# A change to a kernel

A Trainium2 kernel in raw Bass. Each change is traced through the code before it is run; then its result is given, and at the end why.

## The inputs

From the reference program:

~~~python
D_MODEL = 1024
BATCH = 1
SEQ = 256
DEPTH = 2
CHUNK = 64
N_EVEN = (DEPTH + 1) // 2
N_ODD = DEPTH // 2
EPS = 1e-6
NEG_INF = -1e30
HEAD_DIM = 64
A_HEADS = 8
A_KV_HEADS = 2
A_GROUP = A_HEADS // A_KV_HEADS
A_WINDOW = 128
A_WIN_CHUNKS = A_WINDOW // CHUNK
B_HEADS = 8
B_LEFT_CHUNKS = 8
B_MAX_REL = 256
A_Q_W = A_HEADS * HEAD_DIM
A_KV_W = A_KV_HEADS * HEAD_DIM
B_W = B_HEADS * HEAD_DIM
IN_W = A_Q_W + 2 * A_KV_W + 3 * B_W
IN_SPLITS = [A_Q_W, A_Q_W + A_KV_W, A_Q_W + 2 * A_KV_W, A_Q_W + 2 * A_KV_W + B_W, A_Q_W + 2 * A_KV_W + 2 * B_W]
MIX_W = A_Q_W + B_W
C_HEADS = 16
C_Q_LORA = 384
C_KV_LORA = 256
C_NOPE = 64
C_ROPE = 32
C_QK = C_NOPE + C_ROPE
C_V = 64
ROPE_THETA = 10000.0
Q_BLOCK = 128
D_FF = 2816
N_EXPERTS = 8
TOP_K = 2
EXPERT_FF = 3584
kernel_name = "hybrid_chunk_causal_swa_u2_mla_moe"
~~~

The reference program's inputs, by name, type and shape:

~~~text
x: float32 [1, 256, 1024]
ev_attn_norm: float32 [1, 1024]
ev_w_in: float32 [1, 1024, 2304]
ev_a_q_norm: float32 [1, 64]
ev_a_k_norm: float32 [1, 64]
ev_a_sinks: float32 [1, 8]
ev_b_q_norm: float32 [1, 64]
ev_b_k_norm: float32 [1, 64]
ev_b_rel_bias: float32 [1, 8, 513]
ev_w_out: float32 [1, 1024, 1024]
ev_ffn_norm: float32 [1, 1024]
ev_w_gate: float32 [1, 1024, 2816]
ev_w_up: float32 [1, 1024, 2816]
ev_w_down: float32 [1, 2816, 1024]
od_attn_norm: float32 [1, 1024]
od_w_dq: float32 [1, 1024, 384]
od_q_a_norm: float32 [1, 384]
od_w_uq: float32 [1, 384, 1536]
od_w_dkv: float32 [1, 1024, 288]
od_kv_a_norm: float32 [1, 256]
od_w_ukv: float32 [1, 256, 2048]
od_q_norm: float32 [1, 96]
od_k_norm: float32 [1, 96]
od_w_o: float32 [1, 1024, 1024]
od_ffn_norm: float32 [1, 1024]
od_router: float32 [1, 1024, 8]
od_e_gate: float32 [1, 8, 1024, 3584]
od_e_up: float32 [1, 8, 1024, 3584]
od_e_down: float32 [1, 8, 3584, 1024]
~~~

## The kernel

This version passes the check below. Parts that the changes do not touch are left out, as marked.

~~~python
from contextlib import ExitStack
import numpy as np
import concourse.bass as bass
from concourse import mybir
ALU = mybir.AluOpType
ACT = mybir.ActivationFunctionType
AX = mybir.AxisListType
F32 = mybir.dt.float32
F32R = mybir.dt.float32r
I32 = mybir.dt.int32
U32 = mybir.dt.uint32
P = 128
D = 1024
KD = D // P
SEQ = 256
TB = SEQ // P
CHUNK = 64
# ... lines 18 to 20 left out
A_HEADS, A_KV, B_HEADS = 8, 2, 8
IN_W = 2304
MAX_REL = 256
C_HEADS, C_NOPE, C_ROPE, C_V = 16, 64, 32, 64
C_QK = C_NOPE + C_ROPE
# ... lines 26 to 32 left out
NW = 512
# ... lines 34 to 40 left out
HEADS0 = A_HEADS + B_HEADS
HEADS = HEADS0 + C_HEADS
KBUFS = 4
LANES = 128 + 256
CHUNKS = (2, 2, 2, 1)
# ... lines 46 to 49 left out
G_FWD = {0: 0, 1: KD, 2: 2 * KD, 3: 3 * KD}
# ... lines 51 to 55 left out
def gain_rows(inputs):
# ... lines 57 to 63 left out
    for row, name in ((G_CQ, "od_q_norm"), (G_CK, "od_k_norm")):
        g[row, 0:C_NOPE] = inputs[name][0, 0:C_NOPE]
    return g
def constants():
# ... lines 68 to 71 left out
    for b, at, keys in ((0, 0, P), (1, P, 2 * P)):
        q = (b * P + np.arange(P))[:, None]
        k = np.arange(keys)[None, :]
        qc, kc = q // CHUNK, k // CHUNK
        c[:, C_DIST + at:C_DIST + at + keys] = np.where((kc <= qc) & (kc >= qc - 1), -np.abs(q - k), NEG)
        c[:, C_MASK + at:C_MASK + at + keys] = np.where(kc <= qc, 0.0, NEG)
# ... lines 78 to 86 left out
def plan(w):
    pieces, quarters = [], []
    def add(stage, src, nk, n, place, kind="", c=0):
        per = 2 if n <= NW else 1
        first = len(quarters)
        for k in range(0, nk, per):
            quarters.append((len(pieces), k, min(per, nk - k)))
        pieces.append(dict(stage=stage, src=src, nk=nk, n=n, place=place, kind=kind, c=c, per=per,
                           q0=first, q1=len(quarters)))
# ... lines 96 to 113 left out
    small += [("uq", cols(w["w_uq"], j * NW, NW), Q_LORA // P, NW) for j in range(3)]
# ... lines 115 to 119 left out
    return pieces, quarters
# ... lines 121 to 132 left out
def trunk(nc, a, out):
# ... lines 134 to 137 left out
    pieces, quarters = plan(weights)
# ... lines 139 to 144 left out
    for p in pieces:
        p["turn"] = uses[p["place"]]
        uses[p["place"]] += 1
    stage_pieces = lambda s: [n for n, p in enumerate(pieces) if p["stage"] == s]
    with ExitStack() as ctx:
# ... lines 150 to 169 left out
        gq = sb("gq", [P, C_QK])
        gk = sb("gk", [P, C_QK])
        sinks = sb("sinks", [P, A_HEADS])
        eps = sb("eps", [P, 1])
        ss = sb("ss", [P, 68])
        rt = sb("rt", [P, 68])
        rinv = sb("rinv", [P, 68])
        nmax = sb("nmax", [P, 2, 4])
        mx = sb("mx", [P, 2, 2])
        esum = sb("esum", [P, 2, 4])
        den = sb("den", [P, 2, 2])
        kr = sb("kr", [P, TB, C_ROPE])
        ident = cst[:, C_ID:C_ID + P]
        NORM = 66
        scratch = ring[:, 5:7, :].rearrange("p a b -> p (a b)")
        proj = scratch[:, 0:TB * IN_W].rearrange("p (t n) -> p t n", t=TB)
        kv = scratch[:, 0:4096].rearrange("p (t n) -> p t n", t=TB)
        qc = scratch[:, 4096:7168].rearrange("p (t n) -> p t n", t=TB)
        kbuf = scratch[:, 7168:7168 + KBUFS * TB * C_QK].rearrange("p (b t n) -> p b t n", b=KBUFS, t=TB)
        hf = h[:, :, :].rearrange("p t n -> p (t n)")
        gsf = gs[:, :, :].rearrange("p t n -> p (t n)")
        acf = act_t[:, :, :].rearrange("p t n -> p (t n)")
        qkT = hf[:, 0:1024].rearrange("p (b n) -> p b n", b=2)
        sc = [hf[:, 1024:1024 + LANES], hf[:, 1024 + LANES:1024 + 2 * LANES], acf[:, 0:LANES]]
        pn = gsf[:, 0:2 * LANES].rearrange("p (b n) -> p b n", b=2)
        pT = y[:, 0:2 * LANES].rearrange("p (b n) -> p b n", b=2)
        turned_k = acf[:, 0:TB * C_ROPE].rearrange("p (t n) -> p t n", t=TB)
        turned_q = acf.rearrange("p (t h n) -> p t h n", t=TB, h=C_HEADS)
        rope_q, rope_k = (y[:, c:c + 2 * TB * C_ROPE].rearrange("p (t n) -> p t n", t=TB)
                          for c in (TB * Q_LORA, TB * Q_LORA + 2 * TB * C_ROPE))
        bias0 = scratch[:, 4608:4608 + B_HEADS * P].rearrange("p (h n) -> p h n", h=B_HEADS)
        bias1 = scratch[:, 5632:5632 + 2 * B_HEADS * P].rearrange("p (h n) -> p h n", h=B_HEADS)
        lat = y[:, 0:TB * Q_LORA].rearrange("p (t n) -> p t n", t=TB)
        lkv = gsf[:, 0:TB * (KV_LORA + C_ROPE)].rearrange("p (t n) -> p t n", t=TB)
        bank = [ctx.enter_context(nc.psum_tensor(f"bank{i}", [P, NW], F32)) for i in range(8)]
        arrived = [sem(f"arrived{i}") for i in range(RING)]
        first_arrived = [sem(f"first_arrived{j}") for j in range(4)]
        hi_ready = sem("hi_ready")
        lo_ready = sem("lo_ready")
        quarter_used = sem("quarter_used")
        x_loaded = [sem("x_loaded_0"), sem("x_loaded_1")]
        consts_loaded = sem("consts_loaded")
        tables_loaded = sem("tables_loaded")
        rows_loaded = sem("rows_loaded")
        gains_loaded = sem("gains_loaded")
        ones_set = sem("ones_set")
        eps_set = sem("eps_set")
        gains_turned = sem("gains_turned")
# ... lines 218 to 227 left out
        copied_dve = sem("copied_dve")
        x_added = sem("x_added")
        squared = sem("squared")
        head_ss = sem("head_ss")
        head_sqrt = sem("head_sqrt")
        head_rinv = sem("head_rinv")
        queries_ready = sem("queries_ready")
# ... lines 235 to 262 left out
        lin = []
        na = nd = 0
        for s in ("in", "out", "dq", "dkv", "uq", "ukv", "o"):
            for j, n in enumerate(stage_pieces(s)):
                add = s in ("out", "o")
                na, nd = na + (not add), nd + (not add)
                lin.append(dict(stage=s, piece=n, j=j, n=pieces[n]["n"], add=add, na=na, nd=nd))
        dest = {"in": lambda t, j, n: proj[:, t, j * NW:j * NW + n], "dq": lambda t, j, n: lat[:, t, :],
                "dkv": lambda t, j, n: lkv[:, t, :], "uq": lambda t, j, n: qc[:, t, j * NW:j * NW + n],
                "ukv": lambda t, j, n: kv[:, t, j * NW:j * NW + n]}
        stage_lin = lambda s: [(i, c) for i, c in enumerate(lin) if c["stage"] == s]
        def sources(g):
# ... lines 275 to 279 left out
            if g < HEADS0:
# ... lines 281 to 284 left out
            c = g - HEADS0
            return (lambda t: qc[:, t, c * C_QK:(c + 1) * C_QK],
                    lambda t: kbuf[:, g % KBUFS, t, :],
                    lambda t: kv[:, t, c * 128 + C_NOPE:(c + 1) * 128], C_QK)
        def o_place(dst, g):
            m = g % HEADS0
# ... lines 291 to 348 left out
        FACTOR = {"in": (NORM, rinv_ready, 1), "dq": (NORM, rinv_ready, 3), "dkv": (NORM, rinv_ready, 3),
                  "uq": (2, lat_rinv, 1), "ukv": (64, lat_rinv, 2)}
# ... lines 351 to 353 left out
        def _(sp):
            sp.dma_start(cst[:, 0:C_DIST], const[:, 0:C_DIST]).then_inc(consts_loaded, 16)
            for half in range(2):
# ... lines 357 to 359 left out
                for j in (2 * half, 2 * half + 1):
                    sp.dma_start(ring[:, 0, j * QUARTER:(j + 1) * QUARTER].rearrange("p (k n) -> p k n", k=2),
                                 pieces[0]["src"][:, 2 * j:2 * j + 2, :]).then_inc(first_arrived[j], 16)
            for n, p in enumerate(pieces):
# ... lines 364 to 366 left out
                before = [m for m in range(n) if pieces[m]["place"] == p["place"]]
                if before:
                    sp.wait_ge(lo_ready, pieces[before[-1]]["q1"])
                if p["stage"] == "ffn" and p["place"] >= 5 and all(pieces[m]["stage"] != "ffn" for m in before):
                    sp.wait_ge(pv_done, HEADS0)
                dst = ring[:, p["place"], 0:p["nk"] * p["n"]].rearrange("p (k n) -> p k n", k=p["nk"])
                sp.dma_start(dst, p["src"]).then_inc(arrived[p["place"]], 16)
            def load(e, i, kind, c, part):
                at = sum(CHUNKS[:c]) * NW
                rows = D // CHUNKS[c]
                if kind == "down":
                    src = a["od_e_down"][0, bass.ds(e, 1), at + part * NW:at + (part + 1) * NW, :].rearrange(
                        "o (k p) n -> p (o k) n", p=P)
                else:
                    src = a["od_e_" + kind][0, bass.ds(e, 1), part * rows:(part + 1) * rows,
                                            at:at + CHUNKS[c] * NW].rearrange("o (k p) n -> p (o k) n", p=P)
                dst = ring[:, i % RING, :].rearrange("p (k n) -> p k n", k=src.shape[1])
                sp.dma_start(dst, src).then_inc(arrived[i % RING], 16)
            for i, (kind, c, part) in enumerate(order):
                if i < RING:
                    before = [m for m in range(len(pieces)) if pieces[m]["place"] == i]
                    sp.wait_ge(lo_ready, pieces[before[-1]]["q1"])
# ... lines 389 to 414 left out
        def experts_pe(pe, three, turn_norm):
# ... lines 416 to 450 left out
            def quarter(s, q):
# ... lines 452 to 454 left out
                for m in range(2):
                    wh, wl = (at[place_of(q)][:, 4 * m:4 * m + 4, :] for at in (e_hi_at, e_lo_at))
# ... lines 457 to 504 left out
        def _(pe):
            normed = {stage_pieces(s)[0]: n for n, s in enumerate(("in", "ffn", "dq"))}
# ... lines 507 to 510 left out
            def product(q, dst, s_hi, s_lo):
                n, k0, kn = quarters[q]
                p = pieces[n]
# ... lines 514 to 516 left out
                for k in range(k0, k0 + kn):
                    for t in range(TB):
                        for o in range(0, p["n"], NW):
                            m = min(NW, p["n"] - o)
                            at = (k - k0) * p["n"] + o
                            mm = three(dst(t, o // NW)[:, 0:m], s_hi(k, t), s_lo(k, t),
                                       w_hi[:, q % SPLITS, at:at + m], w_lo[:, q % SPLITS, at:at + m],
# ... lines 524 to 526 left out
            def flags(p, k):
                if p["kind"] != "down":
                    return k == 0, k == p["nk"] - 1
                lastc = max(x["c"] for x in pieces if x["kind"] == "down")
# ... lines 531 to 533 left out
            def turn_norm(n):
                for b in range(4):
# ... lines 536 to 539 left out
                    for kk in range(2):
                        for t in range(TB):
                            k = 2 * b + kk
                            at = kk * SEQ + t * P
                            mm = pe.transpose(bank[b][:, at:at + P], xres[:, t, k * P:(k + 1) * P], ident)
                    mm.then_inc(hT_turned, 1)
            def projection(stage, s_hi, s_lo):
                for i, c in stage_lin(stage):
                    if i >= 2:
                        prev = lin[i - 2]
                        pe.wait_ge(copied_act, prev["na"])
                        pe.wait_ge(copied_dve, prev["nd"])
                    p = pieces[c["piece"]]
                    for q in range(p["q0"], p["q1"]):
                        product(q, lambda t, half: bank[4 + 2 * (i % 2) + t], s_hi, s_lo)
            def attention(g0, g1):
                for i in range(g0, g1 + 5):
                    if i < g1:
# ... lines 558 to 560 left out
                        if i >= HEADS0:
                            pe.wait_ge(k_ready, i - HEADS0 + 1)
# ... lines 563 to 566 left out
                    if g0 <= j < g1:
# ... lines 568 to 577 left out
                    if g0 <= j < g1:
# ... lines 579 to 584 left out
                    if g0 <= j < g1:
# ... lines 586 to 593 left out
            def ffn():
                chunks = max(pieces[n]["c"] for n in stage_pieces("ffn")) + 1
                width = [min(NW, D_FF - c * NW) for c in range(chunks)]
                def turn(c):
                    pe.wait_ge(hidden_ready, c + 1)
                    for b in range(width[c] // P):
                        for t in range(TB):
                            at = (b % 2) * SEQ + t * P
                            mm = pe.transpose(bank[2 * (c % 2) + b // 2][:, at:at + P],
                                              act_t[:, t, b * P:(b + 1) * P], ident)
                    mm.then_inc(hidden_turned, 1)
                for n in stage_pieces("ffn"):
                    p = pieces[n]
# ... lines 607 to 616 left out
                    for q in range(p["q0"], p["q1"]):
# ... lines 618 to 628 left out
            pe.wait_ge(queries_ready, 1)
            attention(0, HEADS0)
            pe.wait_ge(o_lo, HEADS0)
            projection("out", sT(hT_hi), sT(hT_lo))
            turn_norm(1)
            ffn()
            turn_norm(2)
            projection("dq", sT(hT_hi), sT(hT_lo))
            projection("dkv", sT(hT_hi), sT(hT_lo))
            pe.wait_ge(copied_act, lin[stage_lin("dkv")[-1][0]]["na"])
            pe.wait_ge(copied_dve, lin[stage_lin("dkv")[-1][0]]["nd"])
            for k in range(5):
                for t in range(TB):
                    src = lat[:, t, k * P:(k + 1) * P] if k < 3 else lkv[:, t, (k - 3) * P:(k - 2) * P]
                    mm = pe.transpose(bank[k // 2][:, (k % 2) * SEQ + t * P:(k % 2) * SEQ + (t + 1) * P],
                                      src, ident)
            mm.then_inc(lat_turned, 1)
            pe.wait_ge(lat_lo, 5)
# ... lines 647 to 653 stand in the diff
            experts_pe(pe, three, turn_norm)
        def eights(ap):
            return ap.rearrange("p (a n) -> p a n", a=8)
        def experts_act(act, norm):
            act.wait_ge(gain_row_loaded, 32)
            act.activation(aT_hi[:, 0, 0:KD * N_EXP], router, ACT.Copy)\
               .then_inc(e_once, 1)
            norm(3)
            act.activation(rt[:, 0:1], eps[:, 0:1], ACT.Exp)
            act.wait_ge(h_ready, 1)
            act.dma_start(h_rows.rearrange("(t p) d -> p t d", p=P), h[:, :, :]).then_inc(h_stored, 16)
            act.wait_ge(mask_ready, 1)
            act.activation(route[:, 13, 0:TB], route[:, 12, 0:TB], ACT.Exp).then_inc(e_once, 1)
            act.wait_ge(route_ready, 1)
            over = act.value_load(ids[0:1, 3:4], min_val=0, max_val=OVER)
            slots = over + N_EXP
            act.wait_ge(idx_ready, 1)
            act.activation(gate_cur, gate_next, ACT.Copy).then_inc(gate_taken, 1)
# ... lines 672 to 677 left out
            act.activation(rt[:, 1:2], eps[:, 0:1], ACT.Silu)
# ... lines 679 to 686 left out
            with act.Fori(0, slots) as s:
# ... lines 688 to 700 left out
                for i, (kind, c, part) in enumerate(order):
# ... lines 702 to 706 left out
                    if kind == "gate" and whole:
# ... lines 708 to 710 left out
                        for m in range(CHUNKS[c]):
                            o = act.activation(gsf[:, m * NW:(m + 1) * NW], bank[m][:, :], ACT.Silu)
# ... lines 713 to 720 left out
                for half in range(2):
                    o = act.activation(ye[:, half * NW:(half + 1) * NW], bank[4 + half][:, :], ACT.Copy,
                                       scale=gate_cur)
# ... lines 724 to 728 left out
        def _(act):
# ... lines 730 to 735 left out
            def split_to(q1):
                while split[0] < min(q1, NQ):
                    q = split[0]
                    n, k0, kn = quarters[q]
                    p = pieces[n]
                    if n == 0:
                        act.wait_ge(first_arrived[q], 16)
                    elif k0 == 0:
                        act.wait_ge(arrived[p["place"]], 16 * (p["turn"] + 1))
                    if q >= SPLITS:
                        act.wait_ge(quarter_used, q - SPLITS + 1)
                    m = kn * p["n"]
                    at = k0 * p["n"]
                    act.activation(w_hi[:, q % SPLITS, 0:m], ring[:, p["place"], at:at + m], ACT.Copy)\
                       .then_inc(hi_ready, 1)
                    split[0] += 1
            def load_rows():
# ... lines 753 to 757 left out
                act.dma_start(gq[:, :], a["od_q_norm"].to_broadcast([P, C_QK])).then_inc(rows_loaded, 16)
                act.dma_start(gk[:, :], a["od_k_norm"].to_broadcast([P, C_QK])).then_inc(rows_loaded, 16)
            def norm(n):
                if n == 0:
                    act.dma_start(g_rows[:, :], a["gains"]).then_inc(gains_loaded, 16)
                    act.wait_ge(eps_set, 1)
                    act.activation(rt[:, 0:1], eps[:, 0:1], ACT.Sqrt)
                    split_to(1)
                    act.wait_ge(gain_cols_ready, 1)
                for k in range(KD):
                    if n == 0 and k % 2 == 0 and k:
                        split_to(k // 2 + 1)
                    if k % 2 == 0:
                        act.wait_ge(hT_turned, 4 * n + k // 2 + 1)
                    act.activation(hT_hi[:, k, :], bank[k // 2][:, (k % 2) * SEQ:(k % 2 + 1) * SEQ], ACT.Copy,
                                   scale=g_cols[:, G_FWD[n] + k:G_FWD[n] + k + 1]).then_inc(hT_hi_ready, 1)
# ... lines 774 to 780 left out
                for t in range(TB):
                    sq = act.activation(h[:, t, :], xres[:, t, :], ACT.Square, accum_out=ss[:, NORM + t:NORM + t + 1])
                link(sq)
                act.activation(rt[:, NORM:NORM + TB], ss[:, NORM:NORM + TB], ACT.Sqrt, bias=eps[:, 0:1],
                               scale=1.0 / D).then_inc(norm_sqrt, 1)
            def projection(stage, then=None):
                for i, c in stage_lin(stage):
                    p = pieces[c["piece"]]
                    for q in range(p["q0"], p["q1"]):
                        split_to(q + LEAD)
                    if not c["add"]:
                        act.wait_ge(quarter_used, p["q1"])
                        scale = 1.0
                        if stage in FACTOR:
                            col, ready, n = FACTOR[stage]
                            act.wait_ge(ready, n)
                            scale = rinv[:, col:col + 1]
                        act.activation(dest[stage](0, c["j"], c["n"]), bank[4 + 2 * (i % 2)][:, 0:c["n"]],
                                       ACT.Copy, scale=scale).then_inc(copied_act, 1)
                    if then is not None:
                        then(c["j"], lin[i])
            def attention(g0, g1):
                act.wait_ge(rows_loaded, 48)
                for i in range(g0, g1 + 5):
                    if i < g1:
                        w = sources(i)[3]
                        q_col, k_col = ((G_AQ, G_AK) if i < A_HEADS else (G_BQ, G_BK) if i < HEADS0
                                        else (G_CQ, G_CK))
                        act.wait_ge(qk_turned, i + 1)
                        for at, col in ((0, q_col), (SEQ, k_col)):
# ... lines 811 to 816 stand in the diff
                        b = j % 2
                        act.activation(sc[j % 3][:, 0:P], sc[j % 3][:, 0:P], ACT.Exp, bias=nmax[:, b, 0:1],
                                       accum_out=esum[:, b, 0:1])
                        e = act.activation(sc[j % 3][:, P:LANES], sc[j % 3][:, P:LANES], ACT.Exp, bias=nmax[:, b, 1:2],
                                           accum_out=esum[:, b, 1:2])
                        if j < A_HEADS:
                            e = act.activation(esum[:, b, 2:4], nmax[:, b, 0:2], ACT.Exp,
                                               bias=sinks[:, j:j + 1])
                        e.then_inc(exp_ready, 1)
                    j = i - 4
                    if g0 <= j < g1:
                        act.wait_ge(p_turned, j + 1)
                        act.activation(pT[:, j % 2, :], bank[4 + j % 2][:, 0:LANES], ACT.Copy)\
                           .then_inc(pT_ready, 1)
                    j = i - 5
# ... lines 832 to 837 stand in the diff
                    c = p["c"]
                    if p["kind"] == "down" and p["q1"] == pieces[stage_pieces("ffn")[-1]]["q1"]:
                        turned(c)
                    for q in range(p["q0"], p["q1"]):
                        split_to(q + LEAD)
                    if p["kind"] == "gate":
                        act.wait_ge(quarter_used, p["q1"])
                        act.wait_ge(rinv_ready, 2)
                        for t in range(TB):
                            s = act.activation(gs[:, t, 0:p["n"]], bank[gate_bank(c) + t][:, 0:p["n"]], ACT.Silu,
                                               scale=rinv[:, NORM + t:NORM + t + 1])
                        s.then_inc(silu_ready, 1)
                    if p["kind"] == "up" and c == 0 or p["kind"] == "down" and c < ffn_chunks - 2:
                        turned(c if p["kind"] == "up" else c + 1)
            ffn_chunks = (D_FF + NW - 1) // NW
            def turned(c):
                act.wait_ge(hidden_turned, c + 1)
                for m in range(min(NW, D_FF - c * NW) // (2 * P)):
# ... lines 856 to 859 left out
            def in_squares(j, chunk):
                if j in (1, 3):
                    act.wait_ge(copied_act, chunk["na"])
                    act.wait_ge(copied_dve, chunk["nd"])
                if j == 1:
                    for t in range(TB):
                        act.activation(hf[:, 640 * t:640 * t + 640], proj[:, t, 0:A_V], ACT.Square)\
                           .then_inc(squared, 1)
                if j == 2:
                    act.wait_ge(head_ss, 1)
                    act.activation(rt[:, 0:20], ss[:, 0:20], ACT.Sqrt, bias=eps[:, 0:1], scale=1.0 / HD)\
                       .then_inc(head_sqrt, 1)
                if j == 3:
                    for t in range(TB):
                        act.activation(hf[:, 1024 * t:1024 * t + 1024], proj[:, t, B_Q:B_V], ACT.Square)\
                           .then_inc(squared, 1)
                if j == 4:
                    act.wait_ge(head_ss, 2)
                    act.activation(rt[:, 20:52], ss[:, 20:52], ACT.Sqrt, bias=eps[:, 0:1], scale=1.0 / HD)\
                       .then_inc(head_sqrt, 1)
            projection("in", in_squares)
            attention(0, HEADS0)
# ... lines 882 to 888 left out
            for k in range(5):
                col = G_QA + k
                act.activation(aT_hi[:, k, :], bank[k // 2][:, (k % 2) * SEQ:(k % 2 + 1) * SEQ], ACT.Copy,
                               scale=g_cols[:, col:col + 1]).then_inc(lat_hi, 1)
            act.wait_ge(copied_dve, lin[stage_lin("dkv")[-1][0]]["nd"])
            act.wait_ge(copied_act, lin[stage_lin("dkv")[-1][0]]["na"])
            for t in range(TB):
                act.activation(hf[:, 0:Q_LORA], lat[:, t, :], ACT.Square, accum_out=ss[:, 2 + t:3 + t])
                link(act.activation(hf[:, 384:384 + KV_LORA], lkv[:, t, 0:KV_LORA], ACT.Square,
                                    accum_out=ss[:, 4 + t:5 + t]))
                link(act.activation(hf[:, 0:C_ROPE], lkv[:, t, KV_LORA:], ACT.Square,
                                    accum_out=ss[:, 64 + t:65 + t]))
            act.activation(rt[:, 2:4], ss[:, 2:4], ACT.Sqrt, bias=eps[:, 0:1], scale=1.0 / Q_LORA)
            act.activation(rt[:, 4:6], ss[:, 4:6], ACT.Sqrt, bias=eps[:, 0:1], scale=1.0 / KV_LORA)\
               .then_inc(lat_ss, 1)
            projection("uq")
            act.wait_ge(lat_rinv, 2)
            first_ukv = pieces[stage_pieces("ukv")[0]]["q0"]
            split_to(first_ukv + 3)
            act.wait_ge(copied_dve, lin[stage_lin("uq")[-1][0]]["nd"])
            act.wait_ge(copied_act, lin[stage_lin("uq")[-1][0]]["na"])
            act.activation(hf[:, 0:16 * C_QK], qc[:, 0, :], ACT.Square).then_inc(squared, 1)
            for i, c in stage_lin("ukv"):
                j = c["j"]
                act.wait_ge(quarter_used, first_ukv + j + 1)
                act.activation(kv[:, 0, j * NW:(j + 1) * NW], bank[4 + 2 * (i % 2)][:, :], ACT.Copy,
                               scale=rinv[:, 64:65]).then_inc(copied_act, 1)
                if j == 0:
                    split_to(first_ukv + 4)
                    act.activation(gsf[:, 0:10 * C_QK], qc[:, 1, 0:10 * C_QK], ACT.Square).then_inc(squared, 1)
                    act.activation(y[:, 0:6 * C_QK], qc[:, 1, 10 * C_QK:], ACT.Square).then_inc(squared, 1)
                act.wait_ge(copied_act, c["na"])
                act.wait_ge(copied_dve, c["nd"])
                for t in range(TB):
                    nope = kv[:, t, j * NW:(j + 1) * NW].rearrange("p (h n) -> p h n", h=4)[:, :, 0:C_NOPE]
                    at = 1536 + t * 4 * C_NOPE if j == 0 else (2 * (j - 1) + t) * 4 * C_NOPE
                    if j == 1 and t == 0:
                        act.wait_ge(head_ss, 3)
                    o = act.activation(hf[:, at:at + 4 * C_NOPE].rearrange("p (h n) -> p h n", h=4), nope,
                                       ACT.Square)
                o.then_inc(squared, 1)
                if j == 1:
# ... lines 931 to 939 stand in the diff
        def rope(eng, v, turned, table, link):
            half = C_ROPE // 2
            heads = [P, C_HEADS, half]
            o = None
            for at in (0, half):
                o = eng.tensor_tensor(turned[:, :, at:at + half], v[:, :, half - at:C_ROPE - at],
                                      table[:, C_ROPE + at:C_ROPE + at + half].unsqueeze(1).to_broadcast(heads),
                                      ALU.mult)
            link(o)
            link(eng.tensor_tensor(v, v, table[:, 0:C_ROPE].unsqueeze(1).to_broadcast([P, C_HEADS, C_ROPE]),
                                   ALU.mult))
            return eng.tensor_tensor(v, v, turned, ALU.add)
        def experts_dve(dve, norm, link):
            R = lambda i: route[:, i, :].rearrange("p (t e) -> p t e", e=N_EXP)
            dve.wait_ge(gain_row_loaded, 32)
            dve.wait_ge(e_once, 1)
            dve.tensor_tensor(aT_lo[:, 0, 0:KD * N_EXP], router, aT_hi[:, 0, 0:KD * N_EXP].bitcast(F32), ALU.subtract)
            norm(3)
            for t in range(TB):
                o = dve.scalar_tensor_tensor(h[:, t, :], xres[:, t, :], rinv[:, NORM + t:NORM + t + 1], acf[:, 0:D],
# ... lines 960 to 972 left out
            for n, (src, hot, top) in enumerate(((1, 2, 10), (3, 4, 11))):
                m = route[:, top, 0:TB]
                first = route[:, top, TB:2 * TB]
                link(dve.tensor_reduce(m, R(src), AX.X, ALU.max))
                link(dve.tensor_tensor(R(5), R(src), wide(m), ALU.is_equal))
                link(dve.tensor_tensor(R(5), R(5), R(14), ALU.mult))
                link(dve.tensor_reduce(first, R(5), AX.X, ALU.min))
# ... lines 980 to 1008 left out
            link(dve.tensor_reduce(ids_f[:, 3:4], cnt[:, 1, :], AX.X, ALU.add))
# ... lines 1010 to 1036 left out
            with dve.Fori(0, slots) as s:
# ... lines 1038 to 1042 left out
                def turned(c):
                    dve.wait_ge(e_aT_hi, s * NCH + (c + 1))
                    for part in range(CHUNKS[c]):
                        at = slice(part * NW, (part + 1) * NW)
                        o = dve.tensor_tensor(eT_lo[:, at], bank[6 + part][:, :], eT_hi[:, at].bitcast(F32),
                                              ALU.subtract)
                    o.then_inc(e_aT_lo, 1)
                for i, (kind, c, part) in enumerate(order):
# ... lines 1051 to 1055 left out
                    if kind == "up" and whole:
                        dve.wait_ge(quarter_used, s * EQ + (NQ + 4 * (i + 1)))
                        dve.wait_ge(e_silu, s * NCH + (c + 1))
                        for m in range(CHUNKS[c]):
                            at = slice(m * NW, (m + 1) * NW)
                            o = dve.tensor_tensor(y[:, at], gsf[:, at], bank[2 + m][:, :], ALU.mult)
# ... lines 1062 to 1080 left out
        def _(dve):
# ... lines 1082 to 1091 left out
            def split_to(q1):
                while split[0] < min(q1, NQ):
                    q = split[0]
                    n, k0, kn = quarters[q]
                    p = pieces[n]
                    m = kn * p["n"]
                    at = k0 * p["n"]
                    dve.wait_ge(hi_ready, q + 1)
                    dve.tensor_tensor(w_lo[:, q % SPLITS, 0:m], ring[:, p["place"], at:at + m],
                                      w_hi[:, q % SPLITS, 0:m].bitcast(F32), ALU.subtract).then_inc(lo_ready, 1)
                    split[0] += 1
            def norm(n):
                if n == 0:
# ... lines 1105 to 1110 left out
                    split_to(1)
                for k in range(KD):
                    if n == 0 and k % 2 == 0 and k:
                        split_to(k // 2 + 1)
# ... lines 1115 to 1119 left out
                dve.reciprocal(rinv[:, NORM:NORM + TB], rt[:, NORM:NORM + TB]).then_inc(rinv_ready, 1)
                dve.wait_ge(rinv_ready, n + 1)
            def projection(stage, then=None):
                for i, c in stage_lin(stage):
                    p = pieces[c["piece"]]
                    for q in range(p["q0"], p["q1"]):
                        split_to(q + LEAD)
                    dve.wait_ge(quarter_used, p["q1"])
                    if not c["add"]:
# ... lines 1129 to 1134 left out
                        o.then_inc(copied_dve, 1)
# ... lines 1136 to 1141 left out
            def attention(g0, g1):
                dve.wait_ge(rows_loaded, 48)
                dve.wait_ge(tables_loaded, 16)
                for i in range(g0, g1 + 5):
                    n, j = i - 3, i - 1
                    norm_, score = g0 <= n < g1, g0 <= j < g1
# ... lines 1148 to 1153 left out
                    if score:
# ... lines 1155 to 1160 left out
                        else:
                            if j < HEADS0:
# ... lines 1163 to 1166 left out
                            else:
                                c0, c1, hb = 0, 16, j - HEADS0
# ... lines 1169 to 1178 left out
                    if score:
                        dve.wait_ge(dve_step, biased)
                        dve.tensor_reduce(mj[:, 0:1], sj[:, 0:P], AX.X, ALU.max)
                    if norm_:
                        dve.wait_ge(dve_step, inverted)
                        if n >= 2:
                            dve.wait_ge(p_turned, n - 1)
                        dve.tensor_scalar(pn[:, n % 2, 0:P], sn[:, 0:P], den[:, n % 2, 0:1], None, ALU.mult)
                    if score:
                        most = mark(dve.tensor_reduce(mj[:, 1:2], sj[:, P:LANES], AX.X, ALU.max))
                    if norm_:
                        dve.tensor_scalar(pn[:, n % 2, P:LANES], sn[:, P:LANES], den[:, n % 2, 1:2], None, ALU.mult)\
                           .then_inc(p_ready, 1)
                    if score:
                        dve.wait_ge(dve_step, most)
                        if j < A_HEADS:
                            dve.tensor_scalar(nmax[:, j % 2, 0:2], mj, sinks[:, j:j + 1], -1.0, ALU.max, ALU.mult)\
                               .then_inc(max_ready, 1)
                        else:
                            dve.tensor_scalar(nmax[:, j % 2, 0:2], mj, -1.0, None, ALU.mult).then_inc(max_ready, 1)
                    j = i - 5
                    if g0 <= j < g1:
# ... lines 1201 to 1206 stand in the diff
                for m in range(min(NW, D_FF - c * NW) // (2 * P)):
                    two = lambda b: b[:, 2 * m:2 * m + 2, :].rearrange("p a n -> p (a n)")
                    o = dve.tensor_tensor(two(aT_lo), bank[2 * (c % 2) + m][:, :], two(aT_hi).bitcast(F32),
                                          ALU.subtract)
                o.then_inc(aT_lo_ready, 1)
            def ffn():
                for n in stage_pieces("ffn"):
                    p = pieces[n]
                    c = p["c"]
                    if p["kind"] == "down" and n == stage_pieces("ffn")[-1]:
                        turned(c)
                    for q in range(p["q0"], p["q1"]):
                        split_to(q + LEAD)
                    if p["kind"] == "up":
                        dve.wait_ge(quarter_used, p["q1"])
                        dve.wait_ge(silu_ready, c + 1)
                        for t in range(TB):
# ... lines 1224 to 1234 left out
            dve.memset(eps[:, :], EPS).then_inc(eps_set, 1)
# ... lines 1236 to 1240 left out
            def in_sums(j):
                if j == 1:
                    for t in range(TB):
                        dve.wait_ge(squared, t + 1)
                        o = dve.tensor_reduce(ss[:, 10 * t:10 * t + 10],
                                              hf[:, 640 * t:640 * t + 640].rearrange("p (h n) -> p h n", n=HD),
                                              AX.X, ALU.add)
                    o.then_inc(head_ss, 1)
                if j == 2:
                    dve.wait_ge(head_sqrt, 1)
                    link(dve.reciprocal(rinv[:, 0:20], rt[:, 0:20]))
# ... lines 1252 to 1255 left out
                    o.then_inc(queries_ready, 1)
                if j == 3:
                    for t in range(TB):
                        dve.wait_ge(squared, TB + t + 1)
                        o = dve.tensor_reduce(ss[:, 20 + 16 * t:36 + 16 * t],
                                              hf[:, 1024 * t:1024 * t + 1024].rearrange("p (h n) -> p h n", n=HD),
                                              AX.X, ALU.add)
                    o.then_inc(head_ss, 1)
                if j == 4:
                    dve.wait_ge(head_sqrt, 2)
                    dve.reciprocal(rinv[:, 20:52], rt[:, 20:52]).then_inc(head_rinv, 1)
            projection("in", in_sums)
            attention(0, HEADS0)
# ... lines 1269 to 1276 left out
                col = G_QA + k
                dve.scalar_tensor_tensor(aT_lo[:, k, :], bank[k // 2][:, (k % 2) * SEQ:(k % 2 + 1) * SEQ],
                                         g_cols[:, col:col + 1], aT_hi[:, k, :].bitcast(F32), ALU.mult,
                                         ALU.subtract).then_inc(lat_lo, 1)
            dve.wait_ge(lat_ss, 1)
            dve.reciprocal(rinv[:, 2:4], rt[:, 2:4]).then_inc(lat_rinv, 1)
            dve.reciprocal(rinv[:, 64:66], rt[:, 4:6]).then_inc(lat_rinv, 1)
            dve.wait_ge(lat_rinv, 2)
            src = lkv[:, :, KV_LORA:]
            half = C_ROPE // 2
            dve.wait_ge(ropes_set, 1)
            for at in (0, half):
                dve.tensor_tensor(turned_k[:, :, at:at + half], src[:, :, half - at:C_ROPE - at],
                                  rope_k[:, :, C_ROPE + at:C_ROPE + at + half], ALU.mult)
            link(dve.tensor_tensor(kr[:, :, :], src, rope_k[:, :, 0:C_ROPE], ALU.mult))
            link(dve.tensor_tensor(kr[:, :, :], kr[:, :, :], turned_k, ALU.add))
            projection("uq")
            first_ukv = pieces[stage_pieces("ukv")[0]]["q0"]
            split_to(first_ukv + 3)
            def key_sum(j):
                for t in range(TB):
                    at = 1536 + t * 4 * C_NOPE if j == 0 else (2 * (j - 1) + t) * 4 * C_NOPE
                    col = 32 + 4 * t if j == 0 else 40 + 12 * t + 4 * (j - 1)
                    o = dve.tensor_reduce(ss[:, col:col + 4],
                                          hf[:, at:at + 4 * C_NOPE].rearrange("p (h n) -> p h n", n=C_NOPE),
                                          AX.X, ALU.add)
                return o
            def key_value_out(j):
                i, c = stage_lin("ukv")[j]
# ... lines 1306 to 1318 stand in the diff
               .then_inc(head_ss, 1)
            key_value_out(1)
            dve.wait_ge(squared, 7)
            dve.tensor_reduce(ss[:, 16:26], gsf[:, 0:10 * C_QK].rearrange("p (h n) -> p h n", n=C_QK), AX.X, ALU.add)
            dve.tensor_reduce(ss[:, 26:32], y[:, 0:6 * C_QK].rearrange("p (h n) -> p h n", n=C_QK), AX.X, ALU.add)
            dve.wait_ge(squared, 8)
            link(key_sum(0))
            for t in range(TB):
                o = dve.tensor_scalar(ss[:, 32 + 4 * t:36 + 4 * t], ss[:, 32 + 4 * t:36 + 4 * t], ss[:, 64 + t:65 + t],
                                      None, ALU.add)
            o.then_inc(head_ss, 1)
            key_value_out(2)
# ... lines 1331 to 1337 stand in the diff
            for j in range(1, 4):
                dve.wait_ge(squared, 8 + j)
                o = key_sum(j)
            link(o)
            for t in range(TB):
                o = dve.tensor_scalar(ss[:, 40 + 12 * t:52 + 12 * t], ss[:, 40 + 12 * t:52 + 12 * t],
                                      ss[:, 64 + t:65 + t], None, ALU.add)
            o.then_inc(head_ss, 1)
            dve.wait_ge(head_sqrt, 4)
            dve.reciprocal(rinv[:, 40:64], rt[:, 40:64]).then_inc(head_rinv, 1)
            attention(HEADS0, HEADS)
            projection("o")
            experts_dve(dve, norm, link)
        @block.gpsimd
        def _(pool):
            step = [0]
            def link(ins):
                step[0] += 1
# ... lines 1356 to 1367 left out
            for table, gains in ((rope_q, gq), (rope_k, gk)):
                for at, of in ((0, 0), (half, half), (C_ROPE, half), (C_ROPE + half, 0)):
                    g = gains[:, C_NOPE + of:C_NOPE + of + half].unsqueeze(1).to_broadcast([P, TB, half])
                    o = pool.tensor_tensor(table[:, :, at:at + half], cos_sin[:, :, at:at + half], g, ALU.mult)
# ... lines 1372 to 1375 left out
            pool.wait_ge(head_rinv, 1)
            for t in range(TB):
                v = proj[:, t, B_K:B_V].rearrange("p (h n) -> p h n", n=HD)
                r = rinv[:, 28 + 16 * t:36 + 16 * t]
                o = pool.tensor_tensor(v, v, r.unsqueeze(2).to_broadcast([P, B_HEADS, HD]), ALU.mult)
            o.then_inc(normed_pool, 1)
            def row_sum(dst, src, tmp):
                link(pool.tensor_tensor(tmp[:, :, 0:4], src[:, :, 0:4], src[:, :, 4:8], ALU.add))
                link(pool.tensor_tensor(tmp[:, :, 4:6], tmp[:, :, 0:2], tmp[:, :, 2:4], ALU.add))
                return pool.tensor_tensor(dst.unsqueeze(2), tmp[:, :, 4:5], tmp[:, :, 5:6], ALU.add)
            def make_k(c):
                if c >= KBUFS:
                    pool.wait_ge(qk_turned, HEADS0 + c - KBUFS + 1)
                b = (HEADS0 + c) % KBUFS
                for t in range(TB):
                    col = 32 + 4 * t + c if c < 4 else 40 + 12 * t + c - 4
                    r = rinv[:, col:col + 1]
                    pool.tensor_scalar(kbuf[:, b, t, 0:C_NOPE], kv[:, t, c * 128:c * 128 + C_NOPE], r, None,
# ... lines 1394 to 1399 stand in the diff
                    pool.wait_ge(head_rinv, 3)
                make_k(c)
            pool.wait_ge(pv_done, HEADS)
            pool.dma_start(acf[:, 0:D], a["od_ffn_norm"].to_broadcast([P, D])).then_inc(gain_row_loaded, 16)
            pool.dma_start(router.rearrange("p (k e) -> p k e", e=N_EXP),
                           a["od_router"][0].rearrange("(k p) e -> p k e", p=P)).then_inc(gain_row_loaded, 16)
            def gather():
                pool.indirect_dma_start(he, None, h_rows, bass.IndirectOffsetOnAxis(ap=idx_next, axis=0))\
                    .then_inc(gathered, 16)
            link(pool.memset(zero_u, 0))
            pool.wait_ge(h_stored, 16)
            pool.wait_ge(idx_ready, 1)
            gather()
            pool.tensor_copy(idx_cur, idx_next).then_inc(idx_taken, 1)
            R = lambda i: route[:, i, :].rearrange("p (t e) -> p t e", e=N_EXP)
            pool.wait_ge(route_ready, 1)
            link(pool.memset(cnt[:, 2, :], 0.0))
            for e in range(1, N_EXP):
# ... lines 1418 to 1464 left out
~~~

## The check

Each version is built for the chip and then run in the instruction-level simulator with its race detector on. The run must end, and the outputs must be finite and agree with the reference within bounds. A version can fail by a data race, a semaphore race, a deadlock, NaN or inf, wrong values, a read of memory that it has not written, or a refusal by the build. The simulator fills memory that was never written with NaN and refuses most reads of bytes that still belong to an earlier tile.

## Change 1, to the kernel above

~~~diff
--- before.py
+++ after.py
@@ -647,7 +647,7 @@
             projection("uq", sT(aT_hi), sT(aT_lo))
             projection("ukv", lambda k, t: aT_hi[:, 3 + k, t * P:(t + 1) * P],
                        lambda k, t: aT_lo[:, 3 + k, t * P:(t + 1) * P])
-            pe.wait_ge(queries_ready, 2)
+            pe.wait_ge(queries_ready, 3)
             attention(HEADS0, HEADS)
             pe.wait_ge(o_lo, HEADS)
             projection("o", sT(hT_hi), sT(hT_lo))
@@ -811,6 +811,10 @@
                             o = act.activation(qkT[0:w, i % 2, at:at + SEQ], bank[i % 2][0:w, at:at + SEQ],
                                                ACT.Copy, scale=g_cols[0:w, col:col + 1])
                         o.then_inc(qkT_ready, 1)
+                    if i == HEADS0 + 1:
+                        act.wait_ge(head_ss, 5)
+                        act.activation(rt[:, 40:64], ss[:, 40:64], ACT.Sqrt, bias=eps[:, 0:1], scale=1.0 / C_QK)\
+                           .then_inc(head_sqrt, 1)
                     j = i - 2
                     if g0 <= j < g1:
                         act.wait_ge(max_ready, j + 1)
@@ -832,6 +836,8 @@
                     if g0 <= j < g1:
                         act.wait_ge(pv_done, j + 1)
                         act.activation(o_place(hT_hi, j), o_psum(j), ACT.Copy).then_inc(o_hi, 1)
+                    if g0 and i > g1:
+                        split_to(pieces[stage_pieces("o")[0]]["q0"] + i - g1)
             def ffn():
                 for n in stage_pieces("ffn"):
                     p = pieces[n]
@@ -931,9 +937,6 @@
                     act.wait_ge(head_ss, 4)
                     act.activation(rt[:, 0:40], ss[:, 0:40], ACT.Sqrt, bias=eps[:, 0:1], scale=1.0 / C_QK)\
                        .then_inc(head_sqrt, 1)
-            act.wait_ge(head_ss, 5)
-            act.activation(rt[:, 40:64], ss[:, 40:64], ACT.Sqrt, bias=eps[:, 0:1], scale=1.0 / C_QK)\
-               .then_inc(head_sqrt, 1)
             attention(HEADS0, HEADS)
             projection("o")
             experts_act(act, norm)
@@ -1201,6 +1204,8 @@
                         dve.wait_ge(o_hi, j + 1)
                         dve.tensor_tensor(o_place(hT_lo, j), o_psum(j), o_place(hT_hi, j).bitcast(F32),
                                           ALU.subtract).then_inc(o_lo, 1)
+                    if g0 and i > g1:
+                        split_to(pieces[stage_pieces("o")[0]]["q0"] + i - g1)
             ffn_chunks = (D_FF + NW - 1) // NW
             def turned(c):
                 dve.wait_ge(aT_hi_ready, c + 1)
@@ -1306,13 +1311,10 @@
                 dve.wait_ge(quarter_used, first_ukv + j + 1)
                 dve.tensor_scalar(kv[:, 1, j * NW:(j + 1) * NW], bank[5 + 2 * (i % 2)][:, :], rinv[:, 65:66], None,
                                   ALU.mult).then_inc(copied_dve, 1)
-            def turn_queries(t):
-                dve.wait_ge(squared, 5 + 2 * t)
-                v = qc[:, t, :].rearrange("p (h n) -> p h n", n=C_QK)[:, :, C_NOPE:]
-                return rope(dve, v, turned_q[:, t], rope_q[:, t, :], link)
             dve.wait_ge(squared, 5)
             dve.wait_ge(copied_act, lin[stage_lin("uq")[-1][0]]["na"])
-            turn_queries(0)
+            v = qc[:, 0, :].rearrange("p (h n) -> p h n", n=C_QK)[:, :, C_NOPE:]
+            rope(dve, v, turned_q[:, 0], rope_q[:, 0, :], link).then_inc(queries_ready, 1)
             key_value_out(0)
             split_to(first_ukv + 4)
             dve.tensor_reduce(ss[:, 0:16], hf[:, 0:1536].rearrange("p (h n) -> p h n", n=C_QK), AX.X, ALU.add)\
@@ -1331,7 +1333,6 @@
             dve.wait_ge(head_sqrt, 3)
             dve.reciprocal(rinv[:, 32:40], rt[:, 32:40]).then_inc(head_rinv, 1)
             dve.reciprocal(rinv[:, 0:32], rt[:, 0:32]).then_inc(dve_rinv, 1)
-            turn_queries(1).then_inc(queries_ready, 1)
             dve.wait_ge(dve_rinv, 1)
             dve.tensor_scalar(rinv[:, 0:32], rinv[:, 0:32], C_QK ** -0.5, None, ALU.mult)
             key_value_out(3)
@@ -1394,6 +1395,10 @@
                                        ALU.mult)
                     o = pool.tensor_scalar(kbuf[:, b, t, C_NOPE:], kr[:, t, :], r, None, ALU.mult)
                 o.then_inc(k_ready, 1)
+            pool.wait_ge(squared, 7)
+            pool.wait_ge(copied_dve, lin[stage_lin("uq")[-1][0]]["nd"])
+            v = qc[:, 1, :].rearrange("p (h n) -> p h n", n=C_QK)[:, :, C_NOPE:]
+            rope(pool, v, turned_q[:, 1], rope_q[:, 1, :], link).then_inc(queries_ready, 1)
             pool.wait_ge(head_rinv, 2)
             for c in range(C_HEADS):
                 if c == 4:
~~~

### Trace

1. The hunks in order.
 - PE: the wait before `attention(HEADS0, HEADS)` goes from `queries_ready` 2 to 3.
 - ACT `attention`: a new block at `i == HEADS0 + 1` waits `head_ss` 5, takes the Sqrt of `ss[:, 40:64]` into `rt[:, 40:64]`, and increments `head_sqrt`.
 - ACT `attention`: `if g0 and i > g1: split_to(...)` for the "o" weights.
 - ACT main body: the old `head_ss` 5 wait and Sqrt are removed.
 - DVE `attention`: the same `split_to`.
 - DVE: `turn_queries` goes. The rope of `qc[:, 0]` is inlined and increments `queries_ready`.
 - DVE: `turn_queries(1)` goes, and with it its increment and its wait on `squared` 7.
 - Pool: after waits on `squared` 7 and the "uq" `copied_dve`, it ropes `qc[:, 1]` with `turned_q[:, 1]` and `rope_q[:, 1]`, and increments `queries_ready`.

2. `queries_ready`. The DVE increments it once in `in_sums` at j == 2, for which PE does `pe.wait_ge(queries_ready, 1)`. Could Pool's new increment meet that first wait? Pool's rope stands behind `pool.wait_ge(squared, 7)`. `squared` gets 2 at j == 1 and 2 at j == 3, so 4 in the "in" stage; 5 comes with the `qc[:, 0]` square, and 6 and 7 with the `qc[:, 1]` squares. Value 7 thus lies far behind the first wait. The second wait needs 3, which is every printed increment, so the order of DVE and Pool does not matter.

3. Pool's rope operands. `qc` is written by ACT at t = 0 and by the DVE at t = 1, and the DVE copies are covered by the `copied_dve` wait. ACT reads `qc[:, 1]` for its squares into `gsf` and `y[:, 0:576]`; these are increments 6 and 7, so Pool's in-place write comes after both reads. `turned_q[:, 1]` is `acf` columns 512 to 1023, while the DVE's `turned_q[:, 0]` is 0 to 511 and `sc[2]` is 0 to 383, so these are disjoint. `rope_q` starts at `y` column 768 and covers 128 columns, beyond both the squares and `pT` (0 to 767). Pool itself wrote that table. All operands are in SBUF, which GpSimd may access. Within `rope`, both dependent stages go through Pool's `link`, whose body is partly left out. The query rope closes on the waits shown.

4. The new ACT block. Its indentation is that of `if i < g1:` and `j = i - 2`, so it is inside the `for i` loop and outside every test on g0. The other added block has `if g0 and i > g1`; this one has only `if i == HEADS0 + 1`. In which call does it fire? `attention` is one function called twice, and its loop is `for i in range(g0, g1 + 5)`. `HEADS0 = A_HEADS + B_HEADS = 16`, so the condition is i == 17.
 - Second call, `attention(16, 32)`: i runs 16 to 36, so 17 is the second trip.
 - First call, `attention(0, 16)`: i runs 0 to 20. At i = 0 and at i = 8 the block is skipped. At i = 16 `i < g1` is already false and the tail is running. At i = 17 the condition holds.
 The block is therefore emitted in the first call too.

5. What does `head_ss` hold when ACT reaches i = 17 of the first call? In `in_sums` the DVE increments it at j == 1 (value 1) and at j == 3 (value 2). ACT's waits at j == 2 and j == 4 take 1 and 2. The next increments printed on the DVE are after "uq": the reduce of `hf[:, 0:1536]` into `ss[:, 0:16]` (3), the sum with `ss[:, 64 + t]` for the first four key heads (4), and the one for columns 40 to 63 (5). Does the DVE reach any of these without ACT? The first lies behind `dve.wait_ge(squared, 5)`. ACT emits square number 5 only after `attention(0, HEADS0)`, the FFN and `projection("uq")`. ACT executes its stream in order, so it cannot emit it while stuck at i = 17.

6. Could left-out lines supply the missing counts? The passing code waits for 1, 2, 3, 4 and 5 at successive stages, and the five printed increments match those one for one. The last also needs `squared` 11, of which ACT gives 5 to 11 only after the first attention.

7. The other engines at that moment. In ACT's trip i = 17 the remaining work is j = 15 of the Exp (i - 2), j = 13 of the `pT` copy (i - 4) and j = 12 of `o_hi` (i - 5). None is issued, as the block stands before `j = i - 2`. PE later needs `o_lo` 16 before `projection("out")`. The DVE's `o_lo` for j = 12 waits `o_hi` 13, which ACT never gives. So the DVE stops within its own first attention, PE stops no later than `pe.wait_ge(o_lo, HEADS0)`, and ACT waits for `head_ss` 5. The cycle is ACT on DVE (`head_ss`), DVE on ACT (`o_hi`, and later `squared`).

8. The remaining places, briefly. In the second call, ACT's i = 17 needs only `qk_turned` 18 before the block, and no `max_ready` wait precedes it (first at i = 18), so moving the Sqrt there makes no printed cycle with the DVE's `head_sqrt` 4. The `split_to` blocks have g0 = 16 and start at i = 33, with q1 rising by one per trip, the same on both engines; g0 = 0 disables them in the first call. If the first call could get through, `head_sqrt` would also receive one extra increment, but it never gets that far.

9. Weighing. The query rope and the split blocks hold on the printed lines. The unguarded `i == HEADS0 + 1` is met in the first attention on every schedule, with `head_ss` at 2 against a wait for 5 and no engine able to raise it. The forecast is a deadlock, ahead of any numeric comparison.

Verdict before the run: it deadlocks (chance of passing: 2 in 100).

### Result

The version deadlocked.

~~~text
DeadlockException: Deadlock detected!
simulate(): machine quiescent with 19 timeline(s) still parked — deadlock:
  core 0 I-1032: parked on SemWait { wait: SyncWait { sync_type: semaphore, id: 154, ant_name: Some("pT_ready"), wait_mode: sem_ge_imm, wait_value: Some(14), wait_reg: None }, receive_overhead_ns: 12 }
  core 0 I-3998: parked on SemWait { wait: SyncWait { sync_type: semaphore, id: 136, ant_name: Some("head_ss"), wait_mode: sem_ge_imm, wait_value: Some(5), wait_reg: None }, receive_overhead_ns: 8 }
  core 0 I-5429: parked on SemWait { wait: SyncWait { sync_type: semaphore, id: 156, ant_name: Some("o_hi"), wait_mode: sem_ge_imm, wait_value: Some(13), wait_reg: None }, receive_overhead_ns: 7 }
[cut]
~~~

## Trying a fix

Steps 4 to 7 of the trace found this fault: the block under `if i == HEADS0 + 1:` also runs in `attention(0, HEADS0)`. The message shows ACT parked on `head_ss` 5, the DVE on `o_hi` 13 and PE on `pT_ready` 14; the rest is cut. A guard on `g0` is needed.

~~~diff
--- before.py
+++ after.py
@@ -812,5 +812,5 @@
                                                ACT.Copy, scale=g_cols[0:w, col:col + 1])
                         o.then_inc(qkT_ready, 1)
-                    if i == HEADS0 + 1:
+                    if g0 and i == HEADS0 + 1:
                         act.wait_ge(head_ss, 5)
                         act.activation(rt[:, 40:64], ss[:, 40:64], ACT.Sqrt, bias=eps[:, 0:1], scale=1.0 / C_QK)\
~~~

With `g0` 0 the block is no longer emitted, so the first attention keeps its old stream; with `g0` 16 it fires once, before any `max_ready` wait. `head_sqrt` 4 then arrives once, after `head_ss` 5, and frees the DVE. The remaining risk is a fault that the deadlock hid: Pool's rope through its partly omitted `link`, the order of the key squares against the first scores in `hf`, or the early weight splits. Chance of passing: 77 in 100.

The patched version failed with a data race.

~~~text
RaceCondition: Single-core race (core 0)
WRITE(h) without proper synchronization with prior op READ(h) which is DVE instruction #371, but this WRITE is only synchronized with DVE instructions through #370.
Prior Instruction I-5779 : DVE TensorReduce wait:S[squared]>=9 out=[dt.float32@ss_set+40:[[68, 128], [1, 4]]] in=[dt.float32@h_set:[[2048, 128], [64, 4], [1, 64]]] op=AluOpType.add axis=AxisListType.X 
Current Instruction I-4373 : ACT Activation wait:S[qk_turned]>=17 out=[dt.float32@h_set:[[2048, 96], [1, 256]]] in=[dt.float32@bank0_set:[[512, 96], [1, 256]], 0, dt.float32@g_cols_set+41:[[43, 96], [1, 1]], 0] func=ActivationFunctionType.Copy 
~~~

### A second try, on top of the first

The first try's cause held: the deadlock is gone, and a race that it hid now shows. The printed message pairs the DVE TensorReduce behind `squared` 9, `key_sum(1)`, with ACT's `qkT` copy behind `qk_turned` 17, so i = 16. For j = 1 the squares fill `hf` 0 to 511, and `qkT[0:w, 0]` covers the same columns. j = 2 uses 512 to 1023, which i = 17 overwrites. The removed wait on `head_ss` 5 before the attention ordered both; change 1 put it after those copies. A repair can signal each sum before its half is overwritten. A per-half semaphore does so and leaves the Sqrt inside the attention, while an earlier `head_ss` 5 wait would undo that move. j = 3, columns 1024 to 1535, meets no `qkT` columns.

~~~diff
--- before.py
+++ after.py
@@ -230,4 +230,5 @@
         squared = sem("squared")
         head_ss = sem("head_ss")
+        keys_summed = sem("keys_summed")
         head_sqrt = sem("head_sqrt")
         head_rinv = sem("head_rinv")
@@ -808,4 +809,6 @@
                                         else (G_CQ, G_CK))
                         act.wait_ge(qk_turned, i + 1)
+                        if HEADS0 <= i < HEADS0 + 2:
+                            act.wait_ge(keys_summed, i - HEADS0 + 1)
                         for at, col in ((0, q_col), (SEQ, k_col)):
                             o = act.activation(qkT[0:w, i % 2, at:at + SEQ], bank[i % 2][0:w, at:at + SEQ],
@@ -1340,4 +1343,6 @@
                 dve.wait_ge(squared, 8 + j)
                 o = key_sum(j)
+                if j < 3:
+                    o.then_inc(keys_summed, 1)
             link(o)
             for t in range(TB):
~~~

`keys_summed` reaches 1 and 2 after the reads of the two `qkT` halves, and ACT waits for exactly those counts at i = 16 and 17. The sums need only squares that ACT issued before this attention and earlier PE work, so no cycle appears. The last sum, which goes to `link`, gets no second increment. Later writes to `sc` follow `max_ready`. One more semaphore is used; Pool's rope and the left-out score lines remain the risk. Chance of passing: 84 in 100.

The patched version passed the check.

The pass confirms that the two counts of `keys_summed` and the guard together satisfy the check. The guard alone had ended in the race, the counts were not run without the guard, and the patched version was not run on a chip. The patch cures both faults and keeps the Sqrt inside the attention; the overlap that it removes, of the first two `qkT` copies with their sums, was the race itself. "The sums need only squares" is too narrow: `dve.wait_ge(head_sqrt, 3)` also precedes them. "Later writes to `sc` follow `max_ready`" holds on the printed lines only for ACT's Exp; the scores must be in place before the maxima behind `max_ready` are taken, and the lines that write them are left out.

## Why change 1 failed

The deciding rule for the deadlock comes from the code: a wait cannot be met by increments that lie behind the waiting engine's own later work. In the passing kernel the wait stood before `attention(HEADS0, HEADS)`, outside the function, so it ran once. A chip would hang too; the Trainium skill's page on debugging hangs lists unsatisfiable semaphore waits as a cause.

The second fault has its own rule: a write over a buffer that another engine reads needs a wait on an increment ordered after that read. Engines run unsynchronized, as the Trainium skill's architecture page says.

The trace in hindsight. The forecast was right, by the real cause. Steps 4 and 5 decided it, and step 7 gives the DVE's stop that the message prints. Step 8 is incomplete: it tests the moved wait for a cycle only and misses the reuse of `hf[:, 0:1024]` that the wait had ordered. The second run reported the race for j = 1; the j = 2 pair follows from the same lines but was not reported. Steps 3 and 6 rest partly on left-out lines (Pool's `link`, the DVE copies, other increments). In the patched version the query rope and the `split_to` blocks passed with the rest, though not tested alone.

To carry over. When a wait moves into a function that is called more than once, run its condition over the full loop range of each call, tail trips included. List also the buffer reuse that the wait ordered at its old place.
